# A change to a kernel

A Trainium2 kernel in raw Bass. Each change is traced through the code before it is run; then its result is given, and at the end why.

## The inputs

From the reference program:

~~~python
D_MODEL = 2048
BATCH = 1
SEQ = 256
DEPTH = 1
DEC_BATCH = 8
DEC_SEQ = 4
PAST_LEN = 2048
PAGE_SIZE = 128
LRU_WIDTH = D_MODEL // 2
POOL_WIDTH = D_MODEL - LRU_WIDTH
MIX_WIDTH = LRU_WIDTH + POOL_WIDTH
LRU_HEADS = 8
LRU_HEAD_DIM = LRU_WIDTH // LRU_HEADS
CONV_WIDTH = 4
LRU_C = 8.0
POOL_WINDOWS = (2, 4, 8, 16)
POOL_GROUPS = len(POOL_WINDOWS)
POOL_GROUP_DIM = POOL_WIDTH // POOL_GROUPS
POOL_HIST = max(POOL_WINDOWS) - 1
PEER_HEADS = 8
PEER_NKEYS = 128
PEER_EXPERTS = PEER_NKEYS * PEER_NKEYS
PEER_TOPK = 16
PEER_DKEY = 256
PEER_DHALF = PEER_DKEY // 2
PEER_BLOCK = 128
N_MOD = 6
EPS = 1e-6
kernel_name = 'hymba_rglru_pool_peer_adaln_step'
~~~

The reference program's inputs, by name, type and shape:

~~~text
x_prompt: float32 [1, 256, 2048]
x_sample: float32 [8, 4, 2048]
c_prompt: float32 [1, 2048]
c_sample: float32 [8, 2048]
state_conv: float32 [1, 8, 3, 1024]
state_lru: float32 [1, 8, 1024]
state_pool: float32 [1, 8, 15, 1024]
w_ada: float32 [1, 2048, 12288]
b_ada: float32 [1, 12288]
norm1_g: float32 [1, 2048]
w_in: float32 [1, 2048, 3072]
conv_w: float32 [1, 4, 1024]
conv_b: float32 [1, 1024]
lru_wa: float32 [1, 8, 128, 128]
lru_ba: float32 [1, 8, 128]
lru_wx: float32 [1, 8, 128, 128]
lru_bx: float32 [1, 8, 128]
lru_lambda: float32 [1, 1024]
pool_w: float32 [1, 4, 256, 256]
pool_b: float32 [1, 4, 256]
pool_scale: float32 [1, 1024]
gnorm_lru_g: float32 [1, 1024]
gnorm_pool_g: float32 [1, 1024]
w_out: float32 [1, 2048, 2048]
norm2_g: float32 [1, 2048]
peer_wq: float32 [1, 2048, 2048]
peer_keys: float32 [1, 8, 2, 128, 128]
peer_u: float32 [1, 16384, 2048]
peer_v: float32 [1, 16384, 2048]
final_g: float32 [2048]
~~~

## The kernel

This version passes the check below. Parts that the changes do not touch are left out, as marked.

~~~python
import numpy as np
import concourse.bass as bass
from concourse import mybir
from contextlib import ExitStack, contextmanager
F = mybir.dt.float32
FR = mybir.dt.float32r
BF = mybir.dt.bfloat16
I32 = mybir.dt.int32
U32 = mybir.dt.uint32
ALU = mybir.AluOpType
ACT = mybir.ActivationFunctionType
AX = mybir.AxisListType
P = 128
D = 2048
DC = D // P
SEQ = 256
NB, NS = 8, 4
TD = SEQ
# ... lines 19 to 25 left out
HEADS, TOPK = 8, 16
# ... lines 27 to 33 left out
PL = PAT + NB * PS
PAIRS = [(a, TOPK // (a + 1)) for a in range(8)]
NCAND = sum(n for _, n in PAIRS) + 8
TT = 3
RAW, SPL = 4, 2
NZ = 24
# ... lines 40 to 42 left out
FRONT = [("ada", 1, k) for k in range(DC)] + [("blk", 0, b, k) for b in range(4) for k in range(4)]
# ... lines 44 to 60 left out
_z, _out, _q = ([FRONT.index((k, n)) for n in range(m)] for k, m in (("z", NZ), ("o", DC), ("q", DC)))
SPECIAL = (_z[0], _z[1], _q[0], _q[1])
ZP = NZ + 2 * DC
EG = 8
NG = P // EG
# ... lines 66 to 76 stand in the diff
POOL_AT = [_z[10], _z[10], _z[10] + 1, _z[11] - 1, _z[11], _z[11], _z[11] + 1, _z[12]]
LRUW_AT = POOL_AT[7] + 1
CONV_AT = [_z[12], _z[12] + 1, _z[13], _z[13] + 1, _z[14] + 1, _z[15], _z[16], _z[16] + 1]
LRU_AT = [max(LRUW_AT + 3 + c, CONV_AT[c] + 2) for c in range(8)]
# ... lines 81 to 90 left out
def place(u):
    return NSPLIT + u - M0 if u >= M0 else sum(1 for v in SPLIT_UNITS if v < u)
# ... lines 93 to 98 left out
def rank(u):
    return u - sum(1 for v in SPECIAL if v < u) - sum(1 for v in AUX if v < u)
# ... lines 101 to 105 left out
def issue_at(u):
    if u in _z[2:]:
        return _z[_z.index(u) - 2] - 0.5
    return {_out[0]: _z[22] - 0.5, _out[1]: _z[23] - 0.5}.get(u, u)
ISSUES = sorted((u for u in range(NU) if u not in SPECIAL), key=issue_at)
# ... lines 111 to 144 left out
def tile_shape(i):
    return (P, HEADS) if i < TT - 1 else (P, HEADS * NB * NS // P)
# ... lines 147 to 157 left out
class Chain:
    def __init__(self, eng, sem):
        self.eng, self.sem, self.n, self.base = eng, sem, 0, None
    def done(self, ins):
        ins.then_inc(self.sem, 1)
        self.n += 1
    def wait(self):
        self.eng.wait_ge(self.sem, self.n if self.base is None else self.base + (self.n - self.start))
    def link(self, ins):
        self.done(ins)
        self.wait()
    @contextmanager
    def loop(self, first, end, per):
        count = end - first
        with self.eng.Fori(first, end) as i:
            self.start = self.n
            self.base = i * per + (self.n - first * per)
            yield i
            assert self.n - self.start == per, (self.n - self.start, per)
        self.n = self.start + count * per
        self.base = None
def at_least(eng, sem, value):
    if not isinstance(value, int) or value > 0:
        eng.wait_ge(sem, value)
# ... lines 182 to 185 left out
def hybrid_step(nc, w_stream, vecs_d, c_d, hist_d, x_d, lruw_d, poolw_d, keys_d,
                o_y, o_conv, o_lru, o_pool):
    ctx = ExitStack()
    with ctx:
        def sb(name, shape, dt=F, scope=None):
            return (scope or ctx).enter_context(nc.sbuf_tensor(name, shape, dt))
        def sem(name):
            return ctx.enter_context(nc.semaphore(name))
        raw = sb("raw", [P, RAW, 2048])
        w_hi = sb("w_hi", [P, SPL, 2048], FR)
        w_lo = sb("w_lo", [P, SPL, 2048], FR)
        act_hi = sb("act_hi", [P, DC, T], FR)
        act_lo = sb("act_lo", [P, DC, T], FR)
        x = sb("x", [P, DC, T])
        vecs = sb("vecs", [P, NV])
        mod = sb("mod", [P, 6, DC, NC])
        scale1 = sb("scale1", [P, DC, NC])
        scale2 = sb("scale2", [P, DC, NC])
        ones = sb("ones", [P, P])
        ident = sb("ident", [P, P])
        iota = sb("iota", [P, P])
        epsc = sb("epsc", [P, 1])
        rstd = sb("rstd", [P, 2, T])
        soft = sb("soft", [P, 6, LC])
        fix = sb("fix", [P, 2, HIST])
        o_cv = sb("o_cv", [P, LC, NC, CW - 1])
# ... lines 212 to 217 stand in the diff
        rows = sb("rows", [P, 2 * 2048 + 2 * TD])
        gw_pl = sb("gw_pl", [P, DC * T], FR)
        gw_lo = sb("gw_lo", [P, 2, EG, TD], FR)
        tail = sb("tail", [P, 2048 + 2 * 2048])
        gw_hi = gw_pl[:, 0:2 * EG * TD].rearrange("p (a e t) -> p a e t", e=EG, t=TD)
        prod = rows[:, 2 * 2048:].rearrange("p (a t) -> p a t", t=TD)
        picked = [rows[:, 0:2048], rows[:, 2048:2 * 2048]]
        gates0 = rows[:, 2048:2 * 2048].rearrange("p (k t) -> p k t", t=TD)
        y_out = rows[:, 0:DC * T].rearrange("p (c t) -> p c t", t=T)
        v_sum = tail[:, 0:2048]
        acc = tail[:, 2048:].rearrange("p (a d) -> p a d", d=D)
        gelq = tail[:, 0:DC * T].rearrange("p (k t) -> p k t", t=T)
# ... lines 230 to 236 stand in the diff
        ps = ctx.enter_context(nc.psum_tensor("ps", [P, 4096], F))
        def bank(b, n=512, at=0):
            return ps[:, b * 512 + at:b * 512 + at + n]
        def vec(name):
            o, w = VOFF[name]
            return vecs[:, o:o + w]
        at = [0]
        def carve(n):
            at[0] += n
            assert at[0] <= MIXN
# ... lines 247 to 250 left out
        assert ra_o == DC * T
# ... lines 252 to 275 left out
        own_raw = {_z[0]: view(ra_o, 2048), _z[1]: view(ra_o + 2048, 2048), _q[0]: view(wts_o, 2048), _q[1]: view(gate_o, 2048)}
        x_raw = x[:, :, :].rearrange("p c t -> p (c t)")
        def raw_of(u):
            if u in AUX:
                i = AUX.index(u) % XRAW
# ... lines 281 to 292 left out
        topf = view(carve(2 * HEADS * TOPK), HEADS, 2, TOPK)
        cand = view(carve(HEADS * NCAND), HEADS, NCAND)
        cidx = view(carve(HEADS * NCAND), HEADS, NCAND)
        cand2 = sc2[:, :, 0:NCAND]
        sel = view(carve(3 * P), 3, P)
        gsum = view(carve(HEADS), HEADS)
        best = view(carve(P), HEADS, TOPK)
        bpos = view(carve(P), HEADS, TOPK)
        bposf = view(carve(P), HEADS, TOPK)
        eidx = view(carve(P), HEADS, TOPK)
        eint = view(carve(P), P)
        eint2 = view(carve(P), P)
        assert at[0] <= ROUTEN
# ... lines 306 to 310 left out
        token = soft[:, 1, 0:2]
        loose = keysT[0:NB * NS]
        gelu_dram = nc.dram_tensor("gelus", (NG, P, EG, TD), F, kind="Internal").ap()
        samp_dram = nc.dram_tensor("gelus_sample", (NG, P, EG, SLOTS), F, kind="Internal").ap()
        samp_at = samp_dram.rearrange("g p k (t o) -> (g p k t) o", o=1)
        v_blocks = w_stream.rearrange("r p (k n) -> (r p k) n", n=2 * P)
        def gel_in(g):
            flat = act_hi[:, :, :].rearrange("p c t -> p (c t)").bitcast(F)
            return gw_lo[:, 1].bitcast(F) if g == 0 else flat[:, g % 2 * EG * TD:(g % 2 + 1) * EG * TD].rearrange("p (k t) -> p k t", t=TD)
        def gates_of_group(g):
            flat = act_lo[:, :, :].rearrange("p c t -> p (c t)").bitcast(F)
            return gates0 if g == 0 else flat[:, g % 2 * EG * TD:(g % 2 + 1) * EG * TD].rearrange("p (k t) -> p k t", t=TD)
# ... lines 323 to 328 left out
        pe_unit = sem("pe_unit")
# ... lines 330 to 344 left out
        lnorm_ready, lhi_ready, llo_ready = sem("lnorm_ready"), sem("lhi_ready"), sem("llo_ready")
        conv_ready, lru_mm, sig_ready, loga_ready = sem("conv_ready"), sem("lru_mm"), sem("sig_ready"), sem("loga_ready")
        tanh_ready, a_ready, var_ready, mult_ready = sem("tanh_ready"), sem("a_ready"), sem("var_ready"), sem("mult_ready")
# ... lines 348 to 354 stand in the diff
        rows_in = [sem("rows_in0"), sem("rows_in1")]
        fold_mm, acc_ready, turned = sem("fold_mm"), sem("acc_ready"), sem("turned")
        sel_ready = sem("sel_ready")
        zeros_ready, zero_out = sem("zeros_ready"), sem("zero_out")
        scattered = [sem("scattered0"), sem("scattered1")]
        gate_in = [sem("gate_in0"), sem("gate_in1")]
        gelu_out = [sem("gelu_out0"), sem("gelu_out1")]
# ... lines 362 to 374 left out
        def wait_raw(eng, u):
            if u in SPECIAL:
                eng.wait_ge(own_in[u], 16)
            elif u in AUX:
                eng.wait_ge(aux_in[AUX.index(u) % XRAW], 16 * (AUX.index(u) // XRAW + 1))
            else:
                eng.wait_ge(raw_in[slot(u)], 16 * (turn(u) + 1))
        block = ctx.enter_context(nc.Block())
        made = {}
        @block.sync
# ... lines 385 to 391 stand in the diff
                        sp.wait_ge(t_ready, 1)
                    if n >= XRAW:
                        sp.wait_ge(pe_unit, AUX[n - XRAW] + 1)
                    sp.dma_start(raw_of(u), w_stream[row(u)]).then_inc(aux_in[n % XRAW], 16)
                    continue
                if rank(u) >= RAW:
                    old = BY_RANK[rank(u) - RAW]
                    if plain(old):
                        sp.wait_ge(pe_unit, old + 1)
                    else:
                        sp.wait_ge(lo_ready, lows(old))
# ... lines 403 to 405 left out
                if u == _out[2]:
                    sp.wait_ge(pe_unit, AUX[-1] + 1)
                    sp.dma_start(x[:, :, :], x_d).then_inc(in_x, 16)
                if u == _out[9]:
                    sp.wait_ge(stat_ready, 3)
                    own(_q[0])
                    own(_q[1])
                k = FRONT[u] if u < M0 else ("expert",)
                if k[0] == "blk":
                    r = ORDER.index(("ada", k[1], 4 * k[3]))
                    sp.dma_start(raw[:, slot(u), :].rearrange("p (k n) -> p k n", n=512),
                                 w_stream[r:r + 4, :, 512 * k[2]:512 * k[2] + 512].rearrange("k p n -> p k n")
                                 ).then_inc(raw_in[slot(u)], 16)
                elif u >= V0:
                    g, j, h = v_slot(u)
                    r = row(v_unit(g) + 2 * j)
                    sp.dma_start(raw[:, slot(u), :].rearrange("p (a n) -> p a n", a=2),
                                 w_stream[r:r + 2, :, 1024 * h:1024 * h + 1024].rearrange("a p n -> p a n")
                                 ).then_inc(raw_in[slot(u)], 16)
                else:
                    sp.dma_start(raw[:, slot(u), :], w_stream[row(u)]).then_inc(raw_in[slot(u)], 16)
            sp.wait_ge(states_saved, 2)
            sp.dma_start(o_conv, o_cv[:, :, :, :]).then_inc(out_sem, 16)
            sp.wait_ge(hl_saved, 2)
            sp.dma_start(o_lru, o_hl[:, :, :]).then_inc(out_sem, 16)
            for q in range(NQ):
                c = slice(q * DC // NQ, (q + 1) * DC // NQ)
                sp.wait_ge(out_ready, q + 1)
                sp.dma_start(o_y[:, c], y_out[:, c, :]).then_inc(out_sem, 16)
            sp.wait_ge(out_sem, 16 * (2 + NQ))
            sp.wait_ge(pool_saved, 16)
        @block.gpsimd
        def _(pool):
            ch = Chain(pool, pool_steps)
# ... lines 440 to 445 stand in the diff
            nc.gpsimd.affine_select(out=ident[:, :], in_=ident[:, :], compare_op=ALU.not_equal, fill=1.0,
                                    base=0, pattern=[[-1, P]], channel_multiplier=1).then_inc(consts, 1)
            pool.wait_ge(in_hist, 16)
# ... lines 449 to 463 left out
            def new_lru_state():
                pool.wait_ge(scan_ready, LC)
                nc.gpsimd.tensor_copy(o_hl[:, :, 0], xc[:, :, SEQ - 1]).then_inc(hl_saved, 1)
# ... lines 467 to 498 stand in the diff
                    pool.indirect_dma_start(out=picked[s % 2][:, 2 * P * d:2 * P * (d + 1)], out_offset=None, in_=v_blocks,
                                            in_offset=bass.IndirectOffsetOnAxis(ap=at_row[:, s:s + 1], axis=0),
                                            element_offset=d * P * EG * 2 * P).then_inc(rows_in[s % 2], 16)
# ... lines 502 to 505 left out
            for b in range(2):
                pool.wait_ge(gelu_out[b], 32 * (NG // 2))
            for s in range(SLOTS):
                pool.indirect_dma_start(out=act_s[:, s:s + 1], out_offset=None, in_=samp_at,
                                        in_offset=bass.IndirectOffsetOnAxis(ap=at_gelu[:, s:s + 1], axis=0)
# ... lines 511 to 514 left out
        def _(dve):
            ch = Chain(dve, dve_steps)
            link = ch.link
            V = nc.vector
            def lo(u):
# ... lines 520 to 523 left out
                if old is not None:
                    dve.wait_ge(pe_unit, old + 1)
                V.tensor_tensor(w_lo[:, s, :], raw_of(u), w_hi[:, s, :].bitcast(F), ALU.subtract).then_inc(lo_ready, 1)
            def quarter_of(q):
                return slice(q * DC // NQ, (q + 1) * DC // NQ)
            def sample_scale(q, out, scale):
                c, n = quarter_of(q), DC // NQ
                os = out[:, c, SEQ:T].rearrange("p c (b t) -> p c b t", t=NS)
                link(V.tensor_tensor(os, os, scale[:, c, 1:].unsqueeze(3).to_broadcast([P, n, NB, NS]), ALU.mult))
            def sample_shift(q, out, shift):
                c, n = quarter_of(q), DC // NQ
                os = out[:, c, SEQ:T].rearrange("p c (b t) -> p c b t", t=NS)
                V.tensor_tensor(os, os, shift[:, c, 1:].unsqueeze(3).to_broadcast([P, n, NB, NS]), ALU.add).then_inc(t_ready, 1)
            def prompt_rows(q, out, scale, shift):
                for c in range(q * DC // NQ, (q + 1) * DC // NQ):
                    ch.done(V.tensor_scalar(out[:, c, 0:SEQ], out[:, c, 0:SEQ], scale[:, c, 0:1], shift[:, c, 0:1],
                                            ALU.mult, ALU.add))
            def rows_low(q, out, first):
# ... lines 542 to 544 left out
                V.tensor_tensor(act_lo[:, c, :], out[:, c, :], act_hi[:, c, :].bitcast(F), ALU.subtract).then_inc(alo_ready, 1)
# ... lines 546 to 549 left out
            V.reduce_sum(fold[:, :], ident[:, :].rearrange("p (q n) -> p n q", q=4), axis=AX.X).then_inc(fold_ready, 1)
            dve.wait_ge(in_x, 16)
            link(V.tensor_tensor(work1, x[:, :, :], x[:, :, :], ALU.mult))
            V.reduce_sum(rstd[:, 1, :], work1.rearrange("p c t -> p t c"), axis=AX.X).then_inc(sq_ready, 1)
            dve.wait_ge(in_vecs, 16)
            bias = vec("b_ada").rearrange("p (m b c) -> p m b c", m=6, b=4)
            def mod_part(m):
                j = event(m)
                dve.wait_ge(modT_done, j + 1)
                for b in range(4):
                    mt = bank(6 + m % 2).rearrange("p (c b n) -> p b c n", b=4, n=CPAD)[:, b, :, 0:NC]
                    V.tensor_tensor(mod[:, m, 4 * b:4 * b + 4, :], mt, bias[:, m, b, :].unsqueeze(2).to_broadcast([P, 4, NC]),
                                    ALU.add).then_inc(mod_ready, 1)
# ... lines 563 to 570 left out
            def shift_block(b):
# ... lines 572 to 574 left out
                V.tensor_tensor(mod[:, 0, c, :], mt, bias[:, 0, b, :].unsqueeze(2).to_broadcast([P, 4, NC]),
                                ALU.add).then_inc(mod_ready, 1)
# ... lines 577 to 593 left out
            def pooled(g, s, c0):
# ... lines 595 to 611 left out
                ch.wait()
# ... lines 613 to 647 left out
            def pool_out(c):
                dve.wait_ge(pool_saved, 16)
                dve.wait_ge(pool_mm, c + 1)
                V.tensor_scalar(y_pool[:, c, :], bank(2 + c % 2, T), vec("pool_b")[:, c:c + 1], vec("pool_s")[:, c:c + 1],
                                ALU.add, ALU.mult).then_inc(ypool_ready, 1)
# ... lines 653 to 670 left out
            def recurrence_input():
                dve.wait_ge(a_ready, 1)
                link(V.tensor_tensor(xc, ra, ra, ALU.mult))
                V.scalar_tensor_tensor(out=xc, in0=xc, scalar=1.0, in1=tanhs, op0=ALU.add, op1=ALU.mult).then_inc(var_ready, 1)
# ... lines 675 to 681 left out
            def scan(c):
                V.tensor_tensor_scan(xc[:, c, :], ra[:, c, :], ii[:, c, :], 0.0, ALU.mult, ALU.add).then_inc(scan_ready, 1)
# ... lines 684 to 700 left out
            def pool_low():
                dve.wait_ge(phi_ready, 1)
                dve.wait_ge(pnorm_ready, 1)
                V.tensor_tensor(pl_lo, y_pool, pl_hi.bitcast(F), ALU.subtract).then_inc(plo_ready, 1)
            def lru_norm():
# ... lines 706 to 710 left out
                def low(p):
# ... lines 712 to 714 left out
                    V.tensor_tensor(act_lo[:, c, :], y_lru[:, c, :], act_hi[:, c, :].bitcast(F), ALU.subtract).then_inc(llo_ready, 1)
# ... lines 716 to 734 left out
            for u in range(2 * DC, _out[0]):
                kind = FRONT[u - 1]
                if kind[0] == "z" and kind[1] < 16:
                    n = kind[1]
                    dst, start, step = (pcat, PAT, PS) if n < 8 else (ucat, CAT, CS)
                    dve.wait_ge(pe_unit, u)
# ... lines 741 to 762 left out
            def add_square(c, square):
                link(V.tensor_tensor(square, x[:, c, :], x[:, c, :], ALU.mult))
                n = V.tensor_tensor(rstd[:, 0, :], rstd[:, 0, :], square, ALU.add)
# ... lines 766 to 772 left out
            for c in range(DC):
                if c:
                    lo(next_split(_out[c]))
                dve.wait_ge(pe_unit, _out[c] + 1)
# ... lines 777 to 781 left out
            lo(_q[1])
            inv_std(4, rstd[:, 0, :])
            for q in range(NQ):
                c = quarter_of(q)
                V.tensor_tensor(work2[:, c, :], x[:, c, :], rstd[:, 0, :].unsqueeze(1).to_broadcast([P, DC // NQ, T]),
# ... lines 787 to 793 left out
            for n in range(DC):
                dve.wait_ge(pe_unit, _q[n] + 1)
                V.tensor_copy(qT[:, n, :], bank(n % 2, T)).then_inc(bank_free[n % 2], 1)
                if n < DC - 1:
                    lo(_q[n + 2] if n < DC - 2 else M0)
            mod_part(5)
            pos50 = iota[:, 0:NCAND]
            def top16(src, tmp, vals, idx):
                link(V.max(vals[:, 0:8], src))
                ch.done(V.max_index(idx[:, 0:8], vals[:, 0:8], src))
                link(V.match_replace(tmp, vals[:, 0:8], src, -3.0e38))
                link(V.max(vals[:, 8:16], tmp))
                ch.done(V.max_index(idx[:, 8:16], vals[:, 8:16], tmp))
            now = [0]
            def route(i):
                r, H = tile_shape(i)
                if i < TT - 1:
# ... lines 811 to 817 stand in the diff
                    yield 1.6
                ch.wait()
                V.tensor_scalar(topf[0:r, 0:H, 0, :], topi[0:r, 0:H, 0, :].bitcast(U32), float(P), None, ALU.mult).then_inc(lists_ready, 1)
# ... lines 821 to 826 stand in the diff
                                            topv[0:r, 0:H, 1, 0:n], ALU.add))
                    o += n
                link(V.tensor_tensor(cand[0:r, 0:H, o:], topv[0:r, 0:H, 0, 8:TOPK], topv[0:r, 0:H, 1, 0:1].to_broadcast([r, H, 8]), ALU.add))
                yield 2.4
                for h in range(H):
                    top16(cand[0:r, h, :], cand2[0:r, h % 2, :], best[0:r, h, :], bpos[0:r, h, :].bitcast(U32))
# ... lines 833 to 839 stand in the diff
                    link(V.tensor_tensor(eq[0:r], eq[0:r], cidx[0:r, h:h + 2, :].unsqueeze(2).to_broadcast([r, 2, TOPK, NCAND]), ALU.mult))
                    yield 3.7
                    link(V.reduce_sum(eidx[0:r, h:h + 2, :], eq[0:r], axis=AX.X))
                    yield 1.9
                link(V.tensor_copy(gsum[0:r, 0:H], best[0:r, 0:H, 0]))
                V.tensor_tensor(best[0:r, 0:H], best[0:r, 0:H], gsum[0:r, 0:H].unsqueeze(2).to_broadcast([r, H, TOPK]), ALU.subtract).then_inc(dif_ready, 1)
                made["dif", i] = now[0]
                k = H * TOPK
                e1, e2 = eint[0:r, 0:k].bitcast(I32), eint2[0:r, 0:k].bitcast(I32)
# ... lines 849 to 855 stand in the diff
                    cells(i)
                    yield 1.5
            def cells(i):
                group, where = bposf[:, :, :].rearrange("p h k -> p (h k)"), eidx[:, :, :].rearrange("p h k -> p (h k)")
                e1, e2 = eint[:, :].bitcast(I32), eint2[:, :].bitcast(I32)
                if i == 0:
                    link(V.tensor_tensor(sel[:, 2, :], ident[:, :], iota[:, :], ALU.mult))
# ... lines 863 to 869 stand in the diff
                link(V.scalar_tensor_tensor(out=where, in0=sel[:, 1, :], scalar=float(TD), in1=where, op0=ALU.mult, op1=ALU.add))
                link(V.scalar_tensor_tensor(out=where, in0=group, scalar=float((P - 1) * EG * TD), in1=where, op0=ALU.mult, op1=ALU.add))
                link(V.tensor_copy(cell[:, i], where))
            def until(unit):
                while now[0] < unit:
                    yield None
            def gates_of(i):
                r, H = tile_shape(i)
# ... lines 878 to 887 stand in the diff
                a, t1, m1, m2 = sel[:, 2, SLOTS:2 * SLOTS], sel[:, 0, 64:96], sel[:, 1, 64:96], sel[:, 2, 64:96]
                link(V.tensor_tensor(m1, fold[:, :], iota[:, 0:SLOTS], ALU.mult))
                link(V.reduce_sum(tok, m1, axis=AX.X))
                link(V.tensor_scalar(e2, e1, 3, None, ALU.logical_shift_right))
                link(V.tensor_scalar(e1, e1, EG - 1, None, ALU.bitwise_and))
                link(V.tensor_copy(gf, e2))
                link(V.tensor_copy(kf, e1))
                link(V.scalar_tensor_tensor(out=a, in0=i1, scalar=float(EG), in1=kf, op0=ALU.mult, op1=ALU.add))
                link(V.scalar_tensor_tensor(out=t1, in0=gf, scalar=float(P * EG), in1=a, op0=ALU.mult, op1=ALU.add))
                link(V.tensor_scalar(t1, t1, float(SLOTS), tok, ALU.mult, ALU.add))
                ch.done(V.tensor_copy(at_gelu, t1))
                ch.done(V.tensor_scalar(m1, gf, float(EG), float(4 * EG), ALU.mult, ALU.add))
                link(V.tensor_scalar(m2, gf, float(2 * EG), float(2 * EG), ALU.mult, ALU.add))
                link(V.tensor_tensor(m1, m1, m2, ALU.max))
                link(V.tensor_scalar(m1, m1, float(2 * P - EG), float(M0), ALU.min, ALU.add))
                link(V.scalar_tensor_tensor(out=m1, in0=m1, scalar=float(P * EG), in1=a, op0=ALU.mult, op1=ALU.add))
                ch.done(V.tensor_copy(at_row, m1))
                dve.wait_ge(sel_ready, TT)
                link(V.tensor_copy(gate_s, sel[:, 2, 0:SLOTS]))
                V.tensor_copy(tok, tok).then_inc(pick_ready, 1)
            def choose():
                for i in range(TT):
                    if i:
                        yield from until(made["lists", i - 1] + 2)
                    yield from route(i)
# ... lines 913 to 918 stand in the diff
                par, tile = g % 2, g * EG + k
                if k == 0:
                    dve.wait_ge(gate_in[par], 16 * (g // 2 + 1))
                    dve.wait_ge(gelu_in[par], 16 * (g // 2 + 1))
                src = gel_in(g)
                at_least(dve, gw_ready, tile - 1)
                V.tensor_tensor(prod[:, k % 2, :], src[:, k, :], gates_of_group(g)[:, k, :], ALU.mult).then_inc(prod_done, 1)
            def gated_low(g, k):
                par = g % 2
                dve.wait_ge(gwhi_ready, g * EG + k + 1)
                V.tensor_tensor(gw_lo[:, par, k, :], prod[:, k % 2, :], gw_hi[:, par, k, :].bitcast(F),
                                ALU.subtract).then_inc(gw_ready, 1)
            steps, left = choose(), 0.0
            for n in range(P):
                now[0] = n
                lo(M0 + n + 1)
                if GATE0_AT <= n < GATE0_AT + EG:
                    k = n - GATE0_AT
# ... lines 937 to 939 left out
                if n == GATE0_AT + EG:
                    gated_low(0, EG - 1)
                left = min(left + ROUTE_US, ROUTE_US)
                while left > 0:
                    cost = next(steps, None)
# ... lines 945 to 951 stand in the diff
                    link(V.tensor_tensor(act_s, act_s, gate_s, ALU.mult))
                at_least(dve, rows_used, s)
                dve.wait_ge(rows_in[s % 2], 16 * EG * (s // 2 + 1))
                if s == 0:
                    n = V.tensor_scalar(v_sum, picked[0], act_s[:, 0:1], None, ALU.mult)
                else:
                    n = V.scalar_tensor_tensor(out=v_sum, in0=picked[s % 2], scalar=act_s[:, s:s + 1], in1=v_sum,
                                               op0=ALU.mult, op1=ALU.add)
                n.then_inc(rows_used, 1)
            def add_pair(g, j):
                for t in range(2):
                    b = 2 * (j % 2) + t
                    at_least(dve, vbank_free[b], g * 2 + j // 2 if g < NG - 1 else (NG - 1) * 2)
                    if t == 0:
                        dve.wait_ge(vhalf_done, g * 4 + j + 1)
                    else:
                        dve.wait_ge(pe_unit, v_unit(g) + 2 * j + 2)
# ... lines 969 to 971 left out
                    else:
                        n = V.tensor_tensor(a, a, bank(2 + b), ALU.add)
                    n.then_inc(vbank_free[b] if g < NG - 1 else acc_ready, 1)
            def sample_residual():
# ... lines 976 to 978 left out
                link(V.tensor_tensor(tmp, out, mod[:, 5, :, 1:].unsqueeze(3).to_broadcast([P, DC, NB, NS]), ALU.mult))
                link(V.tensor_tensor(x[:, :, SEQ:T], x[:, :, SEQ:T], v_sum[:, 0:512].rearrange("p (c t) -> p c t", t=NB * NS), ALU.add))
            square = v_sum[:, 512:512 + T]
            def finish(c):
                j, k = divmod(c, 4)
                dve.wait_ge(turned, j + 1)
                V.scalar_tensor_tensor(out=x[:, c, 0:SEQ], in0=bank(j % 2 * 6 + k // 2, SEQ, k % 2 * SEQ), scalar=mod[:, 5, c, 0:1],
                                       in1=x[:, c, 0:SEQ], op0=ALU.mult, op1=ALU.add).then_inc(xnew_ready, 1)
                dve.wait_ge(xnew_ready, c + 1)
                add_square(c, square)
            for n in range(P):
                (g, j, h), k = v_slot(V0 + n), n % EG
                if n < P - 1:
                    lo(V0 + n + 1)
                tiles = (TILES0 if g == 0 else TILES)[k] if g < NG - 1 else ()
                for i in tiles:
                    gated(g + 1, i)
                if n in PICK_AT:
                    weigh_rows(PICK_AT.index(n))
# ... lines 998 to 1004 left out
                if n == 1:
                    for b in range(2):
                        dve.wait_ge(gelu_out[b], 32 * (NG // 2))
# ... lines 1008 to 1021 left out
        def _(act):
            ch = Chain(act, act_steps)
# ... lines 1024 to 1045 left out
            def block_rows(b):
                act.wait_ge(pe_unit, DC + 4 * b + 4)
                rows(b + 1)
            def part_rows(m):
                act.wait_ge(pe_unit, FRONT.index(("ada", m, DC - 1)) + 1)
# ... lines 1051 to 1114 left out
            for u in range(2 * DC, _out[0]):
# ... lines 1116 to 1121 left out
                kind = FRONT[u - 1]
                if kind[0] == "z" and kind[1] >= 16:
                    n = kind[1]
                    act.wait_ge(pe_unit, u)
# ... lines 1126 to 1140 left out
            hi(_q[0])
            hi(_q[1])
            stats(4, rstd[:, 0, :], D, 2)
            for q in range(NQ):
                act.wait_ge(xn_ready, q + 1)
                for c in range(q * DC // NQ, (q + 1) * DC // NQ):
                    ch.done(nc.scalar.activation(work2[:, c, 0:SEQ], work2[:, c, 0:SEQ], ACT.Identity,
                                                 scale=scale2[:, c, 0:1], bias=mod[:, 3, c, 0:1]))
                ch.wait()
                high_quarter(q, T2)
            hi(_q[2])
            act.wait_ge(alo_ready, L3)
            act.dma_start(keysT, keys_d).then_inc(in_keys, 16)
            for n in range(3, DC):
                hi(_q[n])
            part_rows(5)
            hi(M0)
            def score_rows(i):
                r, out = (P, sc) if i < TT - 1 else (T - (TT - 1) * P, loose)
                act.wait_ge(score_mm, i + 1)
                at_least(act, lists_ready, i * 2)
# ... lines 1162 to 1165 left out
                if i == TT - 1:
                    act.wait_ge(score_copied, TT)
                    for g in range(4):
                        act.dma_start(sc[32 * g:32 * g + 32, 0:4, :], loose[:, 4 * g:4 * g + 4, :]).then_inc(packed, 16)
            def exps(i):
                r, H = tile_shape(i)
                act.wait_ge(dif_ready, i + 1)
                nc.scalar.activation(best[0:r, 0:H], best[0:r, 0:H], ACT.Exp).then_inc(exp_ready, 1)
            def tile_gelu(n):
                if n >= 2 * EG and n % EG == 0:
                    act.wait_ge(gelu_out[n // EG % 2], 32 * (n // EG // 2))
                nc.scalar.activation(gelq[:, n % (2 * EG), :], bank(n % 2, T), ACT.Gelu_apprx_tanh).then_inc(bank_free[n % 2], 1)
            def store_gelus(g):
                wait_evacuated(act, ZP + (g + 1) * EG)
                q = gelq[:, g % 2 * EG:(g % 2 + 1) * EG, :]
                act.dma_start(gelu_dram[g], q[:, :, 0:TD]).then_inc(gelu_out[g % 2], 16)
# ... lines 1182 to 1193 stand in the diff
                act.wait_ge(prod_done, g * EG + k + 1)
                nc.scalar.activation(gw_hi[:, g % 2, k, :], prod[:, k % 2, :], ACT.Copy).then_inc(gwhi_ready, 1)
            score_rows(0)
            for n in range(P):
                hi(M0 + n + 1)
                act.wait_ge(pe_unit, M0 + n + 1)
# ... lines 1200 to 1202 left out
                for i in range(1, TT):
                    if n == made["lists", i - 1] + 1:
                        score_rows(i)
# ... lines 1206 to 1213 stand in the diff
                    act.wait_ge(gelu_out[0], 32)
                    load_gates(0)
                    load_gelus(0)
                if GATE0_AT <= n < GATE0_AT + EG:
                    gated_high(0, n - GATE0_AT)
            def scaled(c):
                act.wait_ge(xnew_ready, c + 1)
                nc.scalar.activation(y_out[:, c, :], x[:, c, :], ACT.Copy, scale=vec("final")[:, c:c + 1]).then_inc(xg_ready, 1)
            for n in range(P):
# ... lines 1223 to 1235 stand in the diff
                    load_gelus(g + 2)
                if g < NG - 1:
                    for i in (TILES0 if g == 0 else TILES)[k]:
# ... lines 1239 to 1246 left out
        def _(pe):
            mm = nc.tensor.matmul
            def project(u, slot, b, quarters=None, moved=0):
                s = slot % SPL
                pe.wait_ge(hi_ready, moved + (place(u) + 1))
                for c in range(DC):
                    w = slice(c * P, (c + 1) * P)
# ... lines 1254 to 1259 left out
                for c in range(DC):
                    w = slice(c * P, (c + 1) * P)
                    n = mm(bank(b, T), w_lo[:, s, w], act_hi[:, c, :], start=False, stop=c == DC - 1)
                n.then_inc(pe_unit, 1)
# ... lines 1264 to 1280 left out
            def ada_unit(u, m, k):
# ... lines 1282 to 1288 left out
                n.then_inc(pe_unit, 1)
# ... lines 1290 to 1298 left out
            def block_unit(u, j, k):
# ... lines 1300 to 1305 left out
                n.then_inc(pe_unit, 1)
# ... lines 1307 to 1312 left out
            def part(u, b, chunks, first, last, high, low, ready):
# ... lines 1314 to 1326 left out
                if last:
                    n.then_inc(pe_unit, 1)
# ... lines 1329 to 1373 left out
            for u in range(2 * DC, _out[0]):
                kind = FRONT[u]
# ... lines 1376 to 1404 left out
            for u in range(_out[1] + 1, _q[0]):
                kind = FRONT[u]
# ... lines 1407 to 1421 left out
            for u in range(_q[2], M0):
                kind = FRONT[u]
# ... lines 1424 to 1462 left out
            def second_product(u):
# ... lines 1464 to 1490 left out
                n.then_inc(pe_unit, 1)
# ... lines 1492 to 1553 left out
~~~

## The check

Each version is built for the chip and then run in the instruction-level simulator with its race detector on. The run must end, and the outputs must be finite and agree with the reference within bounds. A version can fail by a data race, a semaphore race, a deadlock, NaN or inf, wrong values, a read of memory that it has not written, or a refusal by the build. The simulator fills memory that was never written with NaN and refuses most reads of bytes that still belong to an earlier tile.

## Change 1, to the kernel above

~~~diff
--- before.py
+++ after.py
@@ -66,11 +66,12 @@
 EARLY = (0, 1, 2, 3)
 V0 = M0 + P
 NU = V0 + P
-ZERO_AT = 18
 ROUTE_US = 3.7
 GATE0_AT = 116
 TILES = ((0, 1), (2,), (3,), (4,), (5,), (6,), (7,), ())
 TILES0 = ((), (0,), (1, 2), (3, 4), (5, 6), (7,), (), ())
+LOAD_AT = 2
+NB8 = P // 8
 SLOTS = NB * NS
 PICK_AT = [12 + 3 * s for s in range(SLOTS)]
 FOLD_AT = P - 2 * EG
@@ -212,6 +213,7 @@
         o_hl = sb("o_hl", [P, LC, NC])
         csil = sb("csil", [P, DC, CPAD])
         fold = sb("fold", [P, CPAD])
+        zeros = sb("zeros", [P, P])
         MIXN = 19456
         with ExitStack() as early:
             mix = sb("mix", [P, MIXN], F, early)
@@ -230,7 +232,7 @@
         spare = tail[:, DC * T:]
         cell = spare[:, 0:2 * P].bitcast(I32).rearrange("p (i s) -> p i s", s=P)
         gate_of = spare[:, 2 * P:4 * P].rearrange("p (i s) -> p i s", s=P)
-        zeros = spare[:, 4 * P:4 * P + EG * TD // 2]
+        same = spare[:, 4 * P:12 * P].rearrange("p (a b) -> p a b", b=P)
         ROUTEN = 2 * 2048 + 2 * TD + DC * T + 2 * EG * TD
         gates_dram = nc.dram_tensor("gates_dense", (NG, P, EG, TD), F, kind="Internal").ap()
         gate_cells = gates_dram.rearrange("g p k (t o) -> (g p k t) o", o=1)
@@ -348,7 +350,7 @@
         soft_a = sem("soft_a")
         scan_ready, hl_saved = sem("scan_ready"), sem("hl_saved")
         score_mm, score_copied, lists_ready = sem("score_mm"), sem("score_copied"), sem("lists_ready")
-        cidx_ready, cidx_used = sem("cidx_ready"), sem("cidx_used")
+        total_ready = sem("total_ready")
         dif_ready, exp_ready = sem("dif_ready"), sem("exp_ready")
         packed = sem("packed")
         pick_ready, act_in, rows_used = sem("pick_ready"), sem("act_in"), sem("rows_used")
@@ -385,7 +387,15 @@
         def _(sp):
             def own(u):
                 sp.dma_start(own_raw[u], w_stream[row(u)]).then_inc(own_in[u], 16)
+            def clear_gates(g):
+                if g == 0:
+                    sp.wait_ge(zeros_ready, 1)
+                sp.dma_start(gates_dram[g].rearrange("p k t -> p (k t)").rearrange("p (a b) -> p a b", b=P),
+                             zeros[:, :].unsqueeze(1).to_broadcast([P, EG * TD // P, P])).then_inc(zero_out, 16)
+            clears = [u for u in ISSUES if u >= _q[2]][:NG]
             for u in ISSUES:
+                if u in clears:
+                    clear_gates(clears.index(u))
                 if u in AUX:
                     n = AUX.index(u)
                     if n == 0:
@@ -440,6 +450,7 @@
             nc.gpsimd.memset(csil[:, :, NC:], 0.0).then_inc(consts, 1)
             nc.gpsimd.memset(ones[:, :], 1.0).then_inc(consts, 1)
             nc.gpsimd.memset(epsc[:, :], EPS).then_inc(consts, 1)
+            nc.gpsimd.memset(zeros[:, :], 0.0).then_inc(zeros_ready, 1)
             nc.gpsimd.iota(iota[:, :], pattern=[[1, P]], base=0, channel_multiplier=0,
                            allow_small_or_imprecise_dtypes=True).then_inc(consts, 1)
             ch.link(nc.gpsimd.memset(ident[:, :], 0.0))
@@ -467,32 +478,16 @@
                 nc.gpsimd.tensor_copy(o_hl[:, :, 1:], by_seq(xc_f, CAT, CS)[:, :, :, NS - 1]).then_inc(hl_saved, 1)
             new_states()
             new_lru_state()
-            def pair_indices(i):
-                r, H = tile_shape(i)
-                pool.wait_ge(lists_ready, i * 2 + 2)
-                if i == 0:
-                    nc.gpsimd.memset(zeros, 0.0).then_inc(zeros_ready, 1)
-                at_least(pool, cidx_used, i)
-                for a, n in PAIRS:
-                    o = sum(m for b, m in PAIRS if b < a)
-                    nc.gpsimd.tensor_tensor(cidx[0:r, 0:H, o:o + n], topf[0:r, 0:H, 0, a:a + 1].to_broadcast([r, H, n]),
-                                            topf[0:r, 0:H, 1, 0:n], ALU.add).then_inc(cidx_ready, 1)
-                nc.gpsimd.tensor_tensor(cidx[0:r, 0:H, NCAND - 8:], topf[0:r, 0:H, 0, 8:TOPK],
-                                        topf[0:r, 0:H, 1, 0:1].to_broadcast([r, H, 8]), ALU.add).then_inc(cidx_ready, 1)
-            for i in range(TT):
-                pair_indices(i)
-            def scatter_gates(h):
-                for i in range(TT - 1):
-                    at_least(pool, scattered[i], 16 * TOPK * h)
-                    for s in range(TOPK * h, TOPK * (h + 1)):
-                        pool.indirect_dma_start(out=gate_cells,
-                                                out_offset=bass.IndirectOffsetOnAxis(ap=cell[:, i, s:s + 1], axis=0),
-                                                in_=gate_of[:, i, s:s + 1], in_offset=None, compute_op=ALU.add
-                                                ).then_inc(scattered[i], 16)
-            pool.wait_ge(sel_ready, TT - 1)
-            pool.wait_ge(zero_out, 16 * 2 * NG)
-            for h in range(HEADS):
-                scatter_gates(h)
+            def scatter_gates(i, b):
+                pool.wait_ge(total_ready, i * NB8 + b + 1)
+                for s in range(8 * b, 8 * b + 8):
+                    pool.indirect_dma_start(out=gate_cells,
+                                            out_offset=bass.IndirectOffsetOnAxis(ap=cell[:, i, s:s + 1], axis=0),
+                                            in_=gate_of[:, i, s:s + 1], in_offset=None).then_inc(scattered[i], 16)
+            pool.wait_ge(zero_out, 16 * NG)
+            for i in range(TT - 1):
+                for b in range(NB8):
+                    scatter_gates(i, b)
             def pick_rows(s):
                 at_least(pool, rows_used, s - 1)
                 for d in range(EG):
@@ -811,7 +806,6 @@
                     dve.wait_ge(score_copied, i + 1)
                 else:
                     dve.wait_ge(packed, 64)
-                at_least(dve, cidx_ready, i * 9)
                 for n in range(2 * H):
                     h, p = n // 2, n % 2
                     top16(sc[0:r, n, :], sc2[0:r, n % 2, :], topv[0:r, h, p, :], topi[0:r, h, p, :].bitcast(U32))
@@ -821,6 +815,15 @@
                 made["lists", i] = now[0]
                 V.tensor_copy(topf[0:r, 0:H, 1, :], topi[0:r, 0:H, 1, :].bitcast(U32)).then_inc(lists_ready, 1)
                 yield 0.9
+                dve.wait_ge(lists_ready, i * 2 + 2)
+                o = 0
+                for a, n in PAIRS:
+                    ch.done(V.tensor_tensor(cidx[0:r, 0:H, o:o + n], topf[0:r, 0:H, 0, a:a + 1].to_broadcast([r, H, n]),
+                                            topf[0:r, 0:H, 1, 0:n], ALU.add))
+                    o += n
+                ch.done(V.tensor_tensor(cidx[0:r, 0:H, o:], topf[0:r, 0:H, 0, 8:TOPK],
+                                        topf[0:r, 0:H, 1, 0:1].to_broadcast([r, H, 8]), ALU.add))
+                yield 2.0
                 o = 0
                 for a, n in PAIRS:
                     ch.done(V.tensor_tensor(cand[0:r, 0:H, o:o + n], topv[0:r, 0:H, 0, a:a + 1].to_broadcast([r, H, n]),
@@ -833,7 +836,6 @@
                     yield 1.4
                 ch.wait()
                 link(V.tensor_copy(bposf[0:r, 0:H], bpos[0:r, 0:H].bitcast(U32)))
-                dve.wait_ge(cidx_ready, i * 9 + 9)
                 for h in range(0, H, 2):
                     link(V.tensor_tensor(eq[0:r], pos50[0:r].unsqueeze(1).unsqueeze(1).to_broadcast([r, 2, TOPK, NCAND]),
                                          bposf[0:r, h:h + 2, :].unsqueeze(3).to_broadcast([r, 2, TOPK, NCAND]), ALU.is_equal))
@@ -849,7 +851,7 @@
                 link(V.tensor_copy(e1, eidx[0:r, 0:H].rearrange("p h k -> p (h k)")))
                 ch.done(V.tensor_scalar(e2, e1, 7, None, ALU.logical_shift_right))
                 link(V.tensor_scalar(e1, e1, P - 1, None, ALU.bitwise_and))
-                V.tensor_copy(sel[0:r, 0, 0:k], e2).then_inc(cidx_used, 1)
+                ch.done(V.tensor_copy(sel[0:r, 0, 0:k], e2))
                 ch.done(V.tensor_copy(sel[0:r, 1, 0:k], e1))
                 yield 1.5
                 if i < TT - 1:
@@ -863,7 +865,6 @@
                     link(V.reduce_sum(token[:, 0:1], sel[:, 2, :], axis=AX.X))
                     ch.done(V.tensor_scalar(token[:, 1:2], token[:, 0:1], float(P), None, ALU.add))
                 ch.wait()
-                dve.wait_ge(cidx_used, i + 1)
                 link(V.tensor_scalar(e2, e1, 3, None, ALU.logical_shift_right))
                 ch.done(V.tensor_copy(group, e2))
                 link(V.tensor_scalar(where, sel[:, 0, :], float(EG * TD), token[:, i:i + 1], ALU.mult, ALU.add))
@@ -878,10 +879,16 @@
                 dve.wait_ge(exp_ready, i + 1)
                 link(V.reduce_sum(gsum[0:r, 0:H], best[0:r, 0:H], axis=AX.X))
                 link(V.reciprocal(gsum[0:r, 0:H], gsum[0:r, 0:H]))
-                out = gate_of[:, i, :] if i < TT - 1 else sel[0:r, 2, 0:H * TOPK]
-                V.tensor_tensor(out.rearrange("p (h k) -> p h k", k=TOPK), best[0:r, 0:H],
+                V.tensor_tensor(sel[0:r, 2, 0:H * TOPK].rearrange("p (h k) -> p h k", k=TOPK), best[0:r, 0:H],
                                 gsum[0:r, 0:H].unsqueeze(2).to_broadcast([r, H, TOPK]), ALU.mult).then_inc(sel_ready, 1)
                 made["sel", i] = now[0]
+            def shared_cells(i, b):
+                where, mine = eidx[:, :, :].rearrange("p h k -> p (h k)"), slice(8 * b, 8 * b + 8)
+                at_least(dve, total_ready, i * NB8 + b)
+                link(V.tensor_tensor(same, where[:, mine].unsqueeze(2).to_broadcast([P, 8, P]),
+                                     where.unsqueeze(1).to_broadcast([P, 8, P]), ALU.is_equal))
+                link(V.tensor_tensor(same, same, sel[:, 2, :].unsqueeze(1).to_broadcast([P, 8, P]), ALU.mult))
+                V.reduce_sum(gate_of[:, i, mine], same, axis=AX.X).then_inc(total_ready, 1)
             def sample_picks():
                 e1, e2 = eint[:, 0:SLOTS].bitcast(I32), eint2[:, 0:SLOTS].bitcast(I32)
                 i1, gf, kf = sel[:, 0, 0:SLOTS], sel[:, 0, SLOTS:2 * SLOTS], sel[:, 1, SLOTS:2 * SLOTS]
@@ -913,6 +920,11 @@
                     yield from until(made["dif", i] + 2)
                     gates_of(i)
                     yield 0.8
+                    if i < TT - 1:
+                        dve.wait_ge(sel_ready, i + 1)
+                        for b in range(NB8):
+                            shared_cells(i, b)
+                            yield 3.5
                 sample_picks()
                 yield 3.7
             def gated(g, k):
@@ -945,7 +957,7 @@
                     if cost is None:
                         break
                     left -= cost
-            assert next(steps, "end") == "end" and made["sel", TT - 1] + 2 < GATE0_AT - 60
+            assert next(steps, "end") == "end" and made["sel", TT - 1] + 2 < GATE0_AT - 20
             def weigh_rows(s):
                 if s == 0:
                     dve.wait_ge(act_in, 16 * SLOTS)
@@ -1182,12 +1194,6 @@
                 act.dma_start(samp_dram[g], q[:, :, TD:T]).then_inc(gelu_out[g % 2], 16)
             def load_gates(g):
                 act.dma_start(gates_of_group(g), gates_dram[g]).then_inc(gate_in[g % 2], 16)
-            def clear_gates(g):
-                if g == 0:
-                    act.wait_ge(zeros_ready, 1)
-                for h in range(2):
-                    act.dma_start(gates_dram[g, :, h * EG // 2:(h + 1) * EG // 2, :], zeros.rearrange("p (k t) -> p k t", t=TD)
-                                  ).then_inc(zero_out, 16)
             def load_gelus(g):
                 act.dma_start(gel_in(g), gelu_dram[g]).then_inc(gelu_in[g % 2], 16)
             def gated_high(g, k):
@@ -1206,8 +1212,6 @@
                 for i in range(TT):
                     if n == made["dif", i] + 1:
                         exps(i)
-                if ZERO_AT <= n < ZERO_AT + NG:
-                    clear_gates(n - ZERO_AT)
                 if n == GATE0_AT - 3:
                     for i in range(TT - 1):
                         act.wait_ge(scattered[i], 16 * HEADS * TOPK)
@@ -1223,13 +1227,14 @@
                 (g, j, h), k = v_slot(V0 + n), n % EG
                 if n < P - 1:
                     hi(V0 + n + 1)
-                if k == 0 and g < NG - 2:
+                if n == 0:
+                    act.wait_ge(gelu_out[1], 32)
+                    act.wait_ge(pe_unit, V0)
+                    load_gates(1)
+                    load_gelus(1)
+                if k == LOAD_AT and g < NG - 2:
                     act.wait_ge(gw_ready, (g + 1) * EG)
-                    if g == 0:
-                        act.wait_ge(gelu_out[1], 32)
-                        act.wait_ge(pe_unit, V0)
-                        load_gates(1)
-                        load_gelus(1)
+                    if g == NG - 4:
                         for b in range(2):
                             act.wait_ge(gelu_out[b], 32 * (NG // 2))
                     load_gates(g + 2)
~~~

### Trace

1. Hunks in order.
   - Constants: `ZERO_AT` goes; `LOAD_AT = 2` and `NB8 = 16` arrive.
   - `zeros` becomes its own [128,128] tensor, and the old place in `spare` becomes `same` [128,8,128].
   - Semaphores `cidx_ready` and `cidx_used` go; `total_ready` arrives.
   - SP issues sixteen `clear_gates`. Pool sets `zeros` early.
   - Pool drops `pair_indices`. The scatters become plain writes in batches of 8 and lose their waits between heads.
   - DVE computes `cidx`, puts gates in `sel[:, 2]`, and sums duplicates in `shared_cells`. The build assert moves to `GATE0_AT - 20`.
   - ACT drops the clears, loads group 1 at n = 0 and loads g+2 at k = 2. Its full `gelu_out` wait moves to g = 12.

2. Space. `tail` has 6144 floats and `gelq` takes DC*T = 16*288 = 4608, so `spare` has 1536. `same` is 4P:12P, which is 512:1536 and ends exactly at the edge. The old `zeros` had the same 1024 floats. The new `zeros` adds 512 bytes per partition. NV and some constants are left out, so the total cannot be formed.

3. Clears. `memset(zeros).then_inc(zeros_ready, 1)` comes before SP's wait for 1 at g = 0. The destination row is 8*256 = 2048 = 16*128 floats, and the source is `[P, 16, P]` with a zero step, which is legal since a source may repeat. `clears` takes the first 16 issued units at or after `_q[2]`: there are fourteen q units plus experts, so 16 exist. `clear_gates` stands before the AUX branch, so a `continue` cannot skip it. `zero_out` reaches 256 and Pool waits `16 * NG` = 256, the full sum, so no partial increment can meet it.

4. `cidx` on DVE. `wait_ge(lists_ready, i*2+2)` covers both `topf` halves: 2, 4, 6. The nine adds are `ch.done`, and the `link` after the `cand` adds waits for them, before `eq` is multiplied by `cidx`. For `cidx`, the waits removed include Pool's `lists_ready` and `cidx_used` and DVE's `cidx_ready`. `topf` and `cidx` now have only DVE readers in the printed lines, and later links finish them before route(i+1).

5. `sel[0:r, 0]` formerly counted on `cidx_used`, now on `ch.done`. `cells` has `ch.wait()` before it reads `sel[:, 0]`. For the last tile, `gates_of` links before `sample_picks` reads it. That closes the removed wait.

6. `shared_cells`. Does `where` still hold cells? `cells(i)` leaves them in `eidx`, and nothing rewrites `eidx` before route(i+1), which the generator starts only after all 16 batches. The largest cell is below 16*128*8*256 = 4194304, exact in fp32. `gates_of` writes all 128 of `sel[:, 2]` for i = 0 and 1, with `wait_ge(sel_ready, i+1)` before the read. In `cells(0)` the identity product in `sel[:, 2]` is consumed by a linked reduction first.

7. Reuse of `same`: b = 0, i = 0 needs none; b = 7 waits for 7; i = 1, b = 0 waits for 16; the last batch waits for 31. Each guards the previous reduction's read. The output `gate_of[:, i, mine]` is [128,8], matching the reduction. Equal cells sum the same row in the same order, so duplicates get identical bits.

8. Scatter source. `total_ready` value i*16+b+1 follows the finished `cell` copy, which was linked. Pool batch 0 of tile 0 waits 1, a middle one (i=1, b=4) waits 21, the last waits 32. The increments per tile are 128*16 = 2048, exactly ACT's `16 * HEADS * TOPK`.

9. Scatter destination. Within one DMA, the 128 partitions are 128 tokens, so indices are unique, as the Trainium skill's DMA page requires. Tile 0 and tile 1 differ by 128 in token. Across two DMAs of a tile, however, two heads may choose one expert for one token: among 128 picks of 16384 this is likely somewhere in 256 tokens. Both plain writes are then in flight on one queue with no semaphore between them, and that skill page says two DMAs through one engine are not ordered. The values are the same bits, so memory ends correct in either order. Whether the detector resolves indirect cells by address and flags them is not shown. The old code had 32 in flight over the same `gate_cells` view, so a whole-tensor rule for all indirect writes is unlikely, though accumulates might be treated apart.

10. Build assert. Each `shared_cells` step costs 3.5 against 3.7 per slot, so 32 steps take about 30 slots; `cidx` adds 3*2.0, about 2 more. The old bound gave `made["sel", 2]` at most 53. Near 86 now, plus 2, is under 96. `sample_picks` follows soon, well before n = 127.

11. Group 1 load at n = 0, without `gw_ready` 8. It writes the upper halves of `act_hi` and `act_lo`. Group 0 uses `gw_lo[:, 1]` and `gates0`, so it does not collide. `wait_ge(pe_unit, V0)` ends PE's reads of the activations. Its DRAM source: `gelu_out[1]` at 32 means both stores of group 1, since group 3's gelus wait for that value first.

12. Loads at k = 2. g = 0 loads group 2 after `gw_ready` 8; g = 6 loads 8 after 56, group 6's buffer being free; g = 13 loads 15 after 112. DVE needs group g+2 only in block g+1, so ACT and DVE do not form a circle. The remaining lows are in lines left out, but the old code needed the same counts earlier, at k = 0.

13. Does the moved `gelu_out` wait expose groups 2 to 13? `tile_gelu` at group 14 waits `gelu_out[0]` for 224, so even groups to 12 have landed. At group 15 it waits `gelu_out[1]` for 224, so odd groups to 13 have landed. At g = 12 ACT waits for all 256 on both before loading 14. The choice of `NG - 4` is exact.

14. `acc` overlays `cell` and `same`. Scatters finished before ACT's n = 113 wait, then `gate_in` reached DVE before any `add_pair`. Ordered.

15. Weighing. Counts, buffers and arithmetic close. The riskiest access is the repeated plain write of one DRAM cell from different heads, kept correct in value by `reduce_sum(gate_of[:, i, mine], same, ...)`, yet not ordered. A pass is the likelier forecast, with a data race on those cells as the main alternative.

Verdict before the run: it passes the check (chance of passing: 64 in 100).

### Result

The version failed with a data race.

~~~text
RaceCondition: Single-core race (core 0)
WRITE(gates_dense) without proper synchronization with prior op WRITE(gates_dense) that updates scattered0 to 128, but this WRITE only waited on scattered0 >= 0. Both are SDMA packets (numbered per (queue, engine) ring, over the whole run, in the order their producers registered them): prior is packet #8 on SWDGE queue 0 (qPoolDynamic) engine 8; current is packet #21 on SWDGE queue 0 (qPoolDynamic) engine 8: same ring (engine 8), but no packet from #8 up to (not including) #21 carries DMB or WB, and a bit on the later packet itself orders nothing before it. Remedy: DMB or WB on the earlier pac [cut]
Prior Instruction I-961 :  PL DMACopy out=[dt.float32@gates_dense_set:[[1, 4194304], [1, 1]]] in=[dt.float32@tail_set+4871:[[6144, 128], [1, 1]], dt.int32@tail_set+4615:[[6144, 128], [1, 1]], R[Pool_last_index_959]] queue=qPoolDynamic mode=Copy oob_is_err=True cce_op=AluOpType.bypass single_packet=False ant_dge_precooked=False  update:S[scattered0]+=16
Current Instruction I-1002 :  PL DMACopy out=[dt.float32@gates_dense_set:[[1, 4194304], [1, 1]]] in=[dt.float32@tail_set+4884:[[6144, 128], [1, 1]], dt.int32@tail_set+4628:[[6144, 128], [1, 1]], R[Pool_last_index_1000]] queue=qPoolDynamic mode=Copy oob_is_err=True cce_op=AluOpType.bypass single_packet=False ant_dge_precooked=False  update:S[scattered0]+=16
~~~

## Trying a fix

Step 9 found it: one cell, two DMAs. `tail_set+4871` and `+4884` are tile 0's gates s = 7 (head 0, `scattered0` to 128) and s = 20 (head 1, waiting for 0). A repair must wait for earlier heads; one head's experts differ. The message is cut after "pac".

~~~diff
--- before.py
+++ after.py
@@ -481,4 +481,6 @@
             def scatter_gates(i, b):
                 pool.wait_ge(total_ready, i * NB8 + b + 1)
+                if b % 2 == 0:
+                    at_least(pool, scattered[i], 16 * 8 * b)
                 for s in range(8 * b, 8 * b + 8):
                     pool.indirect_dma_start(out=gate_cells,
~~~

Before head h the wait counts 256*h, all that the tile has issued so far, so earlier heads have landed; batch 2 waits for 256 and batch 14 for 1792. Both batches of one head hold distinct experts, and tiles differ in token. Pool waits only on its own DMAs there, so no circle forms. The remaining risk is a second fault after the scatters, such as the moved group loads or the left-out lows, though the printed counts close. Chance of passing: 84 in 100.

The patched version passed the check.

The run confirms that the restored waits close this race and that no other fault showed in the simulator; the patched version was not run on a chip. The patch cures the fault: Pool now orders every pair of heads of a tile. The try said that a repair "must wait for earlier heads", which is too strong: the message also names a barrier bit as a remedy. It gives up the overlap between heads of one tile, and so takes back the part of the change that dropped those waits. The scatters stay plain writes in batches of 8.

## Why change 1 failed

The rule, from the message, is that two DMA writes of the same DRAM cell need an order even on one ring, such as a semaphore wait, or, within that ring, a barrier bit on the earlier packet or on one between them. The message prints the whole of `gates_dense` and not the cell. That the two scatters met in one cell is inferred from the pair it names, two heads of one tile, and from the pass once such pairs were ordered. Before the change, `at_least(pool, scattered[i], 16 * TOPK * h)` supplied that order.

On a chip the two writes have no order, but both carry the same sum, and ACT waits for all of them before reading. By the code either order leaves the right value (not run on a chip).

The trace in hindsight. Step 9 found the kind of pair and the missing order, then gave it too little weight: "a whole-tensor rule for all indirect writes is unlikely". That dismissed a coarse rule, while the danger was an address-exact one. The old 32 scatters in flight speak against a coarse rule, but are no precedent for two writes of one cell. They were one head of each tile, with distinct experts inside a head and different tokens between tiles, so no two met in a cell.

Step 1 mentioned lost waits between heads, but no step gave their values or asked what they protected. Equal bits settle the final value, not the data-race check, which asks only whether two accesses are ordered. Step 15 then forecast a pass over a write pair that it called "not ordered". The patched version passed with the wait between heads back in place. The counts 256, 32 and 2048 stand on recounting.

To carry over. When the waits between scatters to DRAM go, whether the scatters accumulate or write plainly, check whether index columns of different DMAs can name one cell. If two of them do in the run and nothing orders them, such as a semaphore wait or, on one ring, a barrier bit, this check reports a race even when the written values are identical.
